# A change to a kernel

A Trainium2 kernel in Tile. Each change is traced through the code before it is run; then its result is given, and at the end why.

## The inputs

From the reference program:

~~~python
D_MODEL = 1024
BATCH = 1
SEQ = 512
DEPTH = 2
CHUNK = 64
N_META = 16
META_PAD = CHUNK - N_META
D_FF = 2816
LN_EPS = 1e-5
DEEPNORM_ALPHA = (2.0 * DEPTH) ** 0.25
DEEPNORM_BETA = (8.0 * DEPTH) ** -0.25
GDN_HEADS = 4
GDN_DK = 128
GDN_DV = 128
GDN_CONV = 4
RWKV_HEADS = 4
RWKV_HEAD = 64
RWKV_DECAY_RANK = 32
RWKV_A_RANK = 32
RWKV_GATE_RANK = 64
RWKV_LNX_EPS = 64e-5
RET_HEADS = 4
RET_DK = 32
RET_DV = 64
ROPE_BASE = 10000.0
D_A = GDN_HEADS * GDN_DV
D_B = RWKV_HEADS * RWKV_HEAD
D_C = RET_HEADS * RET_DV
D_MIX = D_A + D_B + D_C
GDN_QKV = 2 * GDN_HEADS * GDN_DK + GDN_HEADS * GDN_DV
D_A_IN = GDN_QKV + D_A + 2 * GDN_HEADS
D_B_IN = 3 * D_B + RWKV_DECAY_RANK + RWKV_A_RANK + RWKV_GATE_RANK
D_C_IN = 2 * RET_HEADS * RET_DK + 2 * D_C
D_IN = D_A_IN + D_B_IN + D_C_IN
GDN_SPLITS = (GDN_QKV, GDN_QKV + D_A, GDN_QKV + D_A + GDN_HEADS)
RET_SPLITS = (RET_HEADS * RET_DK, 2 * RET_HEADS * RET_DK, 2 * RET_HEADS * RET_DK + D_C)
~~~

The reference program's inputs, by name, type and shape:

~~~text
x: float32 [1, 512, 1024]
meta_tokens: float32 [16, 1024]
ln_g: float32 [2, 3, 1024]
ln_b: float32 [2, 3, 1024]
w_ff1_in: float32 [2, 1024, 5632]
w_ff1_out: float32 [2, 2816, 1024]
w_ff2_in: float32 [2, 1024, 5632]
w_ff2_out: float32 [2, 2816, 1024]
w_in: float32 [2, 1024, 3720]
w_out: float32 [2, 1024, 1024]
gdn_conv_w: float32 [2, 4, 1536]
gdn_a_log: float32 [2, 4]
gdn_dt_bias: float32 [2, 4]
gdn_norm_w: float32 [2, 128]
rwkv_mu: float32 [2, 896]
rwkv_w0: float32 [2, 256]
rwkv_w_up: float32 [2, 32, 256]
rwkv_a0: float32 [2, 256]
rwkv_a_up: float32 [2, 32, 256]
rwkv_g_up: float32 [2, 64, 256]
rwkv_k_k: float32 [2, 256]
rwkv_k_a: float32 [2, 256]
rwkv_r_k: float32 [2, 4, 64]
rwkv_lnx_g: float32 [2, 256]
rwkv_lnx_b: float32 [2, 256]
ret_norm_g: float32 [2, 256]
ret_norm_b: float32 [2, 256]
~~~

## The kernel

This version passes the check below. Parts that the changes do not touch are left out, as marked.

~~~python
import math
from contextlib import ExitStack
import numpy as np
import concourse.bass as bass
import concourse.tile as tile
from concourse import mybir
from concourse._compat import with_exitstack
F32 = mybir.dt.float32
F32R = mybir.dt.float32r
I32 = mybir.dt.int32
AF = mybir.ActivationFunctionType
ALU = mybir.AluOpType
PSUM = bass.MemoryType.PSUM
DRAM = bass.MemoryType.DRAM
L = 2
T = 528
NMAX = 272
NH = (272, 256)
T0 = (0, 272)
NF = 22
GROUPS = ((0, 8), (8, 8), (16, 6))
ALPHA = (2.0 * L) ** 0.25
LN_EPS = 1e-5
RSQRT = (-0.49999807, 0.375001003, -0.314047223, 0.273950612)
SUPERS = (
# ... lines 26 to 28 left out
LEVELS = (16, 32)
DECAY = -0.5 * math.exp(-0.5)
_C = {}
_n = 0
for _name, _w in (("id", 128), ("u2", 128), ("mneg", 64), ("lvl", 2 * 64), ("rm", 128), ("rm0", 32),
                  ("u", 128), ("rot", 128), ("b2", 128), ("hm", 4), ("bm", 2), ("g128", 4), ("g16", 4)):
    _C[_name] = (_n, _n + _w)
    _n += _w
NCST = _n
_P = {}
_n = 0
for _name, _w in (("lng", 24), ("lnb", 24), ("conv", 48), ("mu", 7), ("a0", 2), ("kk", 2), ("ka", 2), ("rk", 2),
                  ("lxg", 2), ("lxb", 2), ("rg", 2), ("rb", 2), ("nw", 1), ("dt", 4), ("al", 4)):
    _P[_name] = (_n, _n + _w)
    _n += _w
NPAR = _n
def bc(ap, axis, shape):
    return ap.unsqueeze(axis).to_broadcast(list(shape))
@with_exitstack
def body(ctx, tc, xT, w1i, w1o, w2i, w2o, win, wba, wout, par, wsm, wupx, cst, tab, out):
    nc = tc.nc
    V, A, G, PE = nc.vector, nc.scalar, nc.gpsimd, nc.tensor
    cp = ctx.enter_context(tc.tile_pool(name="const", bufs=1))
    pp = ctx.enter_context(tc.tile_pool(name="params", bufs=1))
    mid = ctx.enter_context(tc.tile_pool(name="mid", bufs=10))
    wr = ctx.enter_context(tc.tile_pool(name="wraw", bufs=4))
    wh = ctx.enter_context(tc.tile_pool(name="whl", bufs=3))
    wk = ctx.enter_context(tc.tile_pool(name="work", bufs=1))
    st = ctx.enter_context(tc.tile_pool(name="state", bufs=1))
    psA = ctx.enter_context(tc.tile_pool(name="psA", bufs=2, space=PSUM))
    psL = ctx.enter_context(tc.tile_pool(name="psL", bufs=1, space=PSUM))
    psB = ctx.enter_context(tc.tile_pool(name="psB", bufs=2, space=PSUM))
    psC = ctx.enter_context(tc.tile_pool(name="psC", bufs=3, space=PSUM))
    dr = ctx.enter_context(tc.tile_pool(name="dram", bufs=1, space=DRAM))
    RINGS = {
        "ws": (276, 5), "acc": (NMAX, 2), "dg": (NMAX, 2),
        "p2": (2 * NMAX, 12), "p1": (264, 11), "i2": (512, 5), "i1": (256, 2), "c2": (512, 2), "c1": (256, 2),
        "ti": (4, 16), "tp": (4, 18), "s6": (24, 2), "tf": (24, 10),
    }
    def ring(tag, *shape, name="t"):
        return wk.tile([128, *shape], F32, tag=tag, name=name, bufs=RINGS[tag][1])
    def TI(n, name="ti"):
        return ring("ti", n, name=name)
    def TP(n, name="tp"):
        return ring("tp", n, name=name)
    def TF(n, name="tf"):
        return ring("tf", n, name=name)
    def M8(dt=F32, name="m8"):
        return mid.tile([128, 8, NMAX], dt, tag="mid", name=name)
    def bank(pool, name="ps"):
        return pool.tile([128, 512], F32, tag="bank", name=name)
    C = cp.tile([128, NCST], F32, name="cst")
    def consts():
        nc.sync.dma_start(out=C, in_=cst)
        for l in range(L):
            S["par", l] = pp.tile([128, NPAR], F32, name=f"par{l}")
            nc.sync.dma_start(out=S["par", l], in_=par[l])
    cs = {k: C[:, a:b] for k, (a, b) in _C.items()}
    lvl = cs["lvl"].rearrange("p (l i) -> p l i", l=2)
    ones = cp.tile([128, 128], F32, name="ones")
    def tt(e, o, a, b, op):
        e.tensor_tensor(out=o, in0=a, in1=b, op=op)
    def stt(o, a, s, b, op0, op1):
        V.scalar_tensor_tensor(out=o, in0=a, scalar=s, in1=b, op0=op0, op1=op1)
    def ts(e, o, a, s1, op0, s2=None, op1=None):
        if s2 is None:
            e.tensor_scalar(out=o, in0=a, scalar1=s1, scalar2=None, op0=op0)
        else:
            e.tensor_scalar(out=o, in0=a, scalar1=s1, scalar2=s2, op0=op0, op1=op1)
    def act(o, a, f, **kw):
        A.activation(out=o, in_=a, func=f, **kw)
    def mm(o, l, r, start=True, stop=True):
        PE.matmul(o, lhsT=l, rhs=r, start=start, stop=stop)
    def rsqrt(v, n, rows=128, new=TI):
        t, y, p = (new(n, x)[:rows] for x in ("rt", "ry", "rp"))
        ts(V, y.bitcast(I32), v.bitcast(I32), -0.5, ALU.mult, float(0x5F3759DF), ALU.add)
        tt(V, t, y, y, ALU.mult)
        tt(V, t, t, v, ALU.mult)
        ts(V, p, t, -1.0, ALU.add, RSQRT[3], ALU.mult)
        ts(V, t, t, -1.0, ALU.add)
        for c in RSQRT[2::-1]:
            stt(p, p, c, t, ALU.add, ALU.mult)
        stt(y, p, 1.0, y, ALU.add, ALU.mult)
        return y
    def split(hi, lo, x, e=V):
        act(hi, x, AF.Copy)
        tt(e, lo, x, hi.bitcast(F32), ALU.subtract)
    def load_w(src, nk):
        raw = wr.tile([128, 1024], F32, tag="raw", name="raw")
        nc.sync.dma_start(out=raw[:, : nk * 128], in_=src)
        w = wh.tile([128, 2, 8, 128], F32R, tag="whl", name="whl")
        r3 = raw.rearrange("p (k c) -> p k c", k=8)
        for a in range(0, nk, 4):
            b = min(nk, a + 4)
            split(w[:, 0, a:b], w[:, 1, a:b], r3[:, a:b])
        return w
    def mm3(ps, w, x, nk, m=128, first=0):
        n = ps.shape[-1]
        i = 0
        for k in (*range(first, nk), *range(first)):
            for a, b in ((0, 0), (0, 1), (1, 0)):
                PE.matmul(ps, lhsT=w[:, a, k, :m], rhs=x[b][:, k, :n], start=(i == 0), stop=(i == 3 * nk - 1))
                i += 1
    S = {}
    nh, off = list(NH), [0, 0]
    def hv_(hf):
        return S["h", hf][:, :, : nh[hf]]
    def new_hl(hf):
        S["hl", hf] = (M8(F32R, "hi"), M8(F32R, "lo"))
        return S["hl", hf]
    def add_r(hf, m):
        hv = hv_(hf)
        if m == 0:
            S["acc", hf] = ring("acc", nh[hf], name="acc")
        elif m == 1:
            tt(G, S["acc", hf], hv[:, 0], hv[:, 1], ALU.add)
        else:
            tt(G, S["acc", hf], S["acc", hf], hv[:, m], ALU.add)
    def layer_norm(hf, l, j, last=False):
# ... lines 148 to 183 left out
        P = S["par", l]
        def g(i):
            return P[:, g0 + i: g0 + i + 1]
        def b(i):
            return P[:, b0 + i: b0 + i + 1]
        for k in range(0, 8, 2):
# ... lines 190 to 199 left out
            for i in (k, k + 1):
# ... lines 201 to 204 left out
                act(hv[:, i], hv[:, i], AF.Identity, bias=b(i))
    def ff_units(l, wi, wo, j, last=False):
        units = []
        def gate(f, fi):
            def run(hf, w):
                n = nh[hf]
                ps = bank(psA, "gate")[:, :n]
                mm3(ps, w, S["hl", hf], 8)
                t = ring("ws", n, name="tanh")
                act(t, ps, AF.Tanh, scale=0.5)
                m = ring("ws", n, name="m")
                stt(m, t, 1.0, ps, ALU.add, ALU.mult)
                S["m", hf] = m
            return (wi[l, 2 * f], 8, run)
        def up(f, fi):
            def run(hf, w):
                n = nh[hf]
                if fi == 0:
                    S["g", hf] = (M8(F32R, "ghi"), M8(F32R, "glo"))
                g = S["g", hf]
                ps = bank(psA, "up")[:, :n]
                mm3(ps, w, S["hl", hf], 8)
                m = S["m", hf]
                tt(V, m, m, ps, ALU.mult)
                split(g[0][:, fi, :n], g[1][:, fi, :n], m)
            return (wi[l, 2 * f + 1], 8, run)
        def outu(k0, gk, m, lastg):
            def run(hf, w):
                n = nh[hf]
                ps = bank(psA, "ffo")[:, :n]
                mm3(ps, w, S["g", hf], gk)
                hv = hv_(hf)[:, m]
                stt(hv, ps, 0.25 / ALPHA, hv, ALU.mult, ALU.add)
                if lastg and not (last and hf == 1 and m == 7):
                    add_r(hf, m)
            o = (k0 * 8 + m * gk) * 128 * 128
            return (wo[l, o: o + gk * 128 * 128].rearrange("(p c) -> p c", p=128), gk, run)
# ... lines 242 to 251 left out
        def split_x(hf, w):
            n, o = nh[hf], off[hf]
            unspill(hf)
            hl, hv = new_hl(hf), hv_(hf)
            for k in range(0, 8, 2):
                split(hl[0][:, k: k + 2, :n], hl[1][:, k: k + 2, :n], hv[:, k: k + 2])
            S["yl", hf] = (M8(F32R, "yhi"), M8(F32R, "ylo"))
            yl, y = S["yl", hf], S["rt", hf]
            S.pop(("vz", hf))
            for k in (6, 4):
                split(yl[0][:, k: k + 2, :n], yl[1][:, k: k + 2, :n], y[:, k: k + 2, o: o + n])
        def zy(i):
            def run(hf, w):
                n, o = nh[hf], off[hf]
                yl, y = S["yl", hf], S["rt", hf][:, i, o: o + n]
                ps = bank(psA, "z")[:, :n]
                mm3(ps, w, S["hl", hf], 8)
                z = ring("ws", n, name="zt")
                silu2(z, ps, n)
                stt(y, z, S["par2"][:, 7:8], y, ALU.mult, ALU.mult)
                split(yl[0][:, i, :n], yl[1][:, i, :n], y)
            return (win[l, 25 + i], 8, run)
        def split_y(hf, w):
            n, o = nh[hf], off[hf]
            w = slice(o, o + n)
            S["yl", hf] = hl = (M8(F32R, "yhi"), M8(F32R, "ylo"))
            y, vz = S.pop(("rt", hf)), S.pop(("vz", hf))
            for k in (6, 4, 0, 2):
                if k < 4:
                    tt(V, y[:, k: k + 2, w], y[:, k: k + 2, w], vz[:, k + 4: k + 6, w], ALU.mult)
                split(hl[0][:, k: k + 2, :n], hl[1][:, k: k + 2, :n], y[:, k: k + 2, w])
            unspill(hf)
# ... lines 284 to 289 left out
            def run(hf, w, m=m):
                n = nh[hf]
                ps = bank(psA, "out")[:, :n]
                if m == 0:
                    S.pop(("rt", hf), None)
                mm3(ps, w, S["yl", hf], 8, first=4)
                hv = hv_(hf)[:, m]
                stt(hv, ps, 1.0 / ALPHA, hv, ALU.mult, ALU.add)
                add_r(hf, m)
# ... lines 299 to 301 left out
    def run_half(units, hf):
        for src, nk, fn in units:
            fn(hf, load_w(src, nk) if src is not None else None)
    def silu2(dst, x, n, src=None):
        t = ring("ws", n, name="tanh")
        act(t, x, AF.Tanh, scale=0.5)
        stt(dst, t, 1.0, x, ALU.add, ALU.mult)
    def in_units(l):
        P = S["par"]
        units = []
        def keep(hf, name):
            if (name, hf) not in S:
                S[name, hf] = M8(name=name)
            return S[name, hf]
        halo = wk.tile([128, 19, 3], F32, tag="halo", name="halo", bufs=2)
        def ba():
            def run(hf, w):
                n = nh[hf]
                ps = bank(psA, "ba")[:16, :n]
                w, hl = S["wba"], S["hl", hf]
                for a in range(2):
                    for k in range(8):
                        PE.matmul(ps, lhsT=w[:, k], rhs=hl[a][:, k, :n], start=a + k == 0, stop=a + k == 8)
                t = ring("ws", n, name="baT")
                act(t[:16], ps, AF.Copy)
                gdn_gates(hf, t)
            return (None, 0, run)
# ... lines 329 to 403 left out
        def zz(i):
            def run(hf, w):
                n = nh[hf]
                ps = bank(psA, "z")[:, :n]
                mm3(ps, w, S["hl", hf], 8)
                z = ring("ws", n, name="zt")
                silu2(z, ps, n)
                act(keep(hf, "vz")[:, 4 + i, :n], z, AF.Copy, scale=S["par2"][:, 7:8])
            return (win[l, 25 + i], 8, run)
# ... lines 413 to 415 left out
    def inverse_base(dg, dw, nch, Cn):
        BS = 16
# ... lines 418 to 420 left out
        HS = nb * blk
        parts = nch * 8 * nb
        Mg, Am = dg["M"], dw["Am"]
        def M(c, h):
            r = slice(64 * c, 64 * c + Cn)
            return Mg[r, h] if h < 4 else Am[h % 2][r, 2 * c + (h - 4) // 2, :Cn]
        def at(t, off, ap):
            return bass.AP(tensor=t.tensor, offset=t.offset + off, ap=ap)
        key = "md" if nch == 2 else "md0"
        S["ix"] = 1 - S.get("ix", 0)
        md, xd = S[key, S["ix"]], S["xd", S["ix"]]
        for c in range(nch):
            r = slice(64 * c, 64 * c + Cn)
            o = c * 8 * HS
            nc.sync.dma_start(out=at(md, o, [[Cn, Cn], [HS, 4], [1, Cn]]), in_=Mg[r])
            for e in range(2):
                nc.sync.dma_start(out=at(md, o + (4 + e) * HS, [[Cn, Cn], [2 * HS, 2], [1, Cn]]),
                                  in_=Am[e][r, 2 * c: 2 * c + 2, :Cn])
        B = ring("i1", BS, BS, name="B")[:parts]
        nc.sync.dma_start(out=B, in_=at(md, 0, [[blk, parts], [Cn, BS], [1, BS]]))
        XB = ring("i2", 2, BS, BS, name="XB")[:parts]
        X0 = XB[:, 0]
        G.memset(X0, 0.0)
        G.memset(X0.rearrange("p j i -> p (j i)")[:, 0: BS * BS: BS + 1], 1.0)
        tmp = ring("i1", BS, BS, name="tmp")[:parts]
        for k in range(BS - 1, 0, -1):
            sh = (parts, k, BS - k)
            tt(V, tmp[:, :k, k:], bc(B[:, :k, k], 2, sh), bc(X0[:, k, k:], 1, sh), ALU.mult)
            tt(V, X0[:, :k, k:], X0[:, :k, k:], tmp[:, :k, k:], ALU.subtract)
        if nb == 1:
            X = ring("i2", 8, Cn, name="x0")
            xo = S["xd0", S["ix"]]
            nc.sync.dma_start(out=xo, in_=X0)
            nc.sync.dma_start(out=X[:n], in_=at(xo, 0, [[BS, BS], [BS * BS, 8], [1, BS]]))
            return M, X, None
        V.tensor_copy(XB[:, 1], X0.rearrange("p j i -> p i j"))
        for x in range(2):
            nc.sync.dma_start(out=at(xd, x * 16 * HS, [[blk, parts], [Cn, BS], [1, BS]]), in_=XB[:, x])
        X, Y = ring("i2", 8, 64, name="X"), ring("i2", 8, 64, name="Y")
        for x, t in ((1, Y), (0, X)):
            for c in range(nch):
                nc.sync.dma_start(out=t[64 * c: 64 * c + 64], in_=at(xd, (x * 16 + c * 8) * HS, [[Cn, Cn], [HS, 8], [1, Cn]]))
        return M, X, Y
    def inverse_levels(out, M, X, Y, nch):
        if Y is None:
            out["X"] = X
            return
        for li in (0, 1):
            mask = bc(lvl[:, li], 1, (128, 8, 64))
            def prod(f, name):
                p = bank(psB, name).rearrange("p (h i) -> p h i", h=8)
                for h in range(8):
                    for c in range(nch):
                        r = slice(64 * c, 64 * c + 64)
                        l_, r_ = f(r, c, h)
                        mm(p[r, h], l_, r_)
                return p
            pz = prod(lambda r, c, h: (M(c, h), Y[r, h]), "pz")
            Zt = ring("i2", 8, 64, name="Zt")
            tt(V, Zt, pz, mask, ALU.mult)
            yield
            px = prod(lambda r, c, h: (Zt[r, h], X[r, h]), "px")
            X2 = ring("i2", 8, 64, name="X")
            tt(V, X2, X, px, ALU.subtract)
            yield
            if li == 0:
                py = prod(lambda r, c, h: (X[r, h], Zt[r, h]), "py")
                Y2 = ring("i2", 8, 64, name="Y")
                tt(V, Y2, Y, py, ALU.subtract)
                Y = Y2
                yield
            X = X2
        out["X"] = X
    def gdn_gates(hf, baT):
        P = S["par"]
        sup = SUPERS[hf]
        ns = len(sup)
        N4 = ns * 4
        bat = TF(ns * 8, "bat")
        b3 = bat.rearrange("p (s j) -> p s j", s=ns)
        G.memset(bat, 0.0)
        pt = bank(psB, "pba")
        for i, (s, n, _, _, _) in enumerate(sup):
            PE.transpose(pt[:n, 16 * i: 16 * i + 16], baT[:16, s: s + n], cs["id"][:16, :16])
            V.tensor_copy(b3[:n, i], pt[:n, 16 * i: 16 * i + 8])
            tt(V, b3[:n, i], b3[:n, i], pt[:n, 16 * i + 8: 16 * i + 16], ALU.add)
        def v4(t):
            return t.rearrange("p (s j) -> p s j", s=ns)
        beta = wk.tile([128, 16], F32, tag="beta", name="beta", bufs=2)[:, :N4]
        act(v4(beta), b3[:, :, 0:4], AF.Exp, scale=-1.0)
        ts(V, beta, beta, 1.0, ALU.add)
        V.reciprocal(out=beta, in_=beta)
        ax, e, s_, s2, p = (TF(N4, "sp") for _ in range(5))
        dt = P[:, _P["dt"][0]: _P["dt"][1]]
        tt(V, v4(ax), b3[:, :, 4:8], bc(dt, 1, (128, ns, 4)), ALU.add)
        act(e, ax, AF.Abs)
        act(e, e, AF.Exp, scale=-1.0)
        ts(V, s_, e, 2.0, ALU.add)
        V.reciprocal(out=s_, in_=s_)
        tt(V, s_, s_, e, ALU.mult)
        tt(V, s2, s_, s_, ALU.mult)
        ts(V, p, s2, 1.0 / 13, ALU.mult)
        for d in (11, 9, 7, 5, 3):
            stt(p, p, 1.0 / d, s2, ALU.add, ALU.mult)
        stt(p, p, 1.0, s_, ALU.add, ALU.mult)
        ts(V, ax, ax, 0.0, ALU.max)
        stt(ax, p, 2.0, ax, ALU.mult, ALU.add)
        g = TF(N4, "g")
        tt(V, v4(g), v4(ax), bc(S["nega"], 1, (128, ns, 4)), ALU.mult)
        pg = bank(psB, "pg")
        mm(pg[:, :N4], cs["u2"], g)
        Gt = wk.tile([128, 32], F32, tag="G", name="G", bufs=2)
        V.tensor_copy(Gt[:, :N4], pg[:, :N4])
        V.tensor_copy(Gt[:, 16: 16 + N4], g)
        S["beta", hf] = v4(beta)
        S["G", hf] = v4(Gt[:, :N4])
        S["g_", hf] = v4(Gt[:, 16: 16 + N4])
    def gdn_pre(hf, si, d, pool):
        s, n, nch, Cn, _ = SUPERS[hf][si]
        qk = S["qk", hf].rearrange("p (h j) t -> p h j t", j=2)
        ro = lambda c: 64 * c
        g, Gt, beta = S["g_", hf][:n, si], S["G", hf][:, si], S["beta", hf][:n, si]
        def f4(ap, w):
            return ap.rearrange("p (h i) -> p h i", h=4)
        gU = ring("p2", 4, n, name="gU")
        tt(G, gU[:n], bc(cs["u2"][:n, :n], 1, (n, 4, n)), bc(g, 2, (n, 4, n)), ALU.mult)
        pG = bank(pool, "pG")[:, : 4 * n].rearrange("p (h i) -> p h i", h=4)
        mm(pG, ones[:n], gU[:n])
        eG = ring("p2", 4, n, name="eG")
        act(eG, pG, AF.Exp)
        dec = ring("p1", 4, Cn, name="dec")
        kf = TP(4, "kf")
        for c in range(nch):
            r = slice(ro(c), ro(c) + Cn)
            tt(V, dec[r], pG[r, :, c * Cn: c * Cn + Cn], bc(Gt[r], 2, (Cn, 4, Cn)), ALU.subtract)
            tt(V, kf[r], pG[r, :, c * Cn + Cn - 1], Gt[r], ALU.subtract)
        act(kf[:n], kf[:n], AF.Exp)
        tt(G, dec[:n], dec[:n], bc(cs["mneg"][:n, :Cn], 1, (n, 4, Cn)), ALU.add)
        act(dec[:n], dec[:n], AF.Exp)
        gl = wk.tile([128, 2, 4], F32, tag="gl", name="gl", bufs=2)
        for c in range(nch):
            G.tensor_copy(gl[:, c], eG[:, :, c * Cn + Cn - 1])
        yield
        nk, nq = TP(4, "nk"), TP(4, "nq")
        pq = bank(pool, "pq").rearrange("p (h d) -> p h d", h=4)
        kd = ring("p2", 4, 128, name="kd")
        for h in range(4):
            PE.transpose(pq[:n, h], qk[:, h, 1, s: s + n], cs["id"])
        for h in range(4):
            act(kd[:n, h], pq[:n, h], AF.Square, accum_out=nq[:n, h: h + 1])
        yield
        pk = bank(pool, "pk").rearrange("p (h d) -> p h d", h=4)
        for h in range(4):
            PE.transpose(pk[:n, h], qk[:, h, 0, s: s + n], cs["id"])
        for h in range(4):
            act(kd[:n, h], pk[:n, h], AF.Square, accum_out=nk[:n, h: h + 1])
        yield
        ts(V, nk[:n], nk[:n], 4e-6, ALU.add)
        ts(V, nq[:n], nq[:n], 4e-6, ALU.add, 1e-5 * 128, ALU.mult)
        rk = rsqrt(nk[:n], 4, n, new=TP)
        sk, D = TP(4, "sk"), TP(4, "D")
        stt(sk[:n], nk[:n], 0.5, rk, ALU.mult, ALU.mult)
        tt(V, D[:n], rk, rk, ALU.mult)
        tt(V, D[:n], D[:n], beta, ALU.mult)
        tt(V, kd[:n], pk[:n], bc(kf[:n], 2, (n, 4, 128)), ALU.mult)
        pv = bank(pool, "pv").rearrange("p (h d) -> p h d", h=4)
        for h in range(4):
            PE.transpose(pv[:n, h], S["vz", hf][:, h, s: s + n], cs["id"])
        vs = S["vz", hf][:, 0:4, s: s + n] if n == 128 else ring("p2", 4, 128, name="vs")
        tt(V, vs[:n], pv[:n], bc(sk[:n], 2, (n, 4, 128)), ALU.mult)
        yield
        pA = bank(pool, "pA")[:, : 8 * Cn].rearrange("p (h j i) -> p h j i", h=4, j=2)
        for h in range(4):
            for c in range(nch):
                cc = slice(s + c * Cn, s + c * Cn + Cn)
                mm(pA[ro(c): ro(c) + Cn, h], qk[:, h, 0, cc], qk[:, h, :, cc])
        qeT, keT = qk[:, :, 1, s: s + n], qk[:, :, 0, s: s + n]
        if si or hf:
            tt(G, qeT, qeT, eG, ALU.mult)
            tt(G, keT, keT, eG, ALU.mult)
        dD, M, qd = ring("p1", 4, Cn, name="dD"), ring("p1", 4, Cn, name="M"), ring("p1", 4, Cn, name="qd")
        tt(G, dD[:n], dec[:n], bc(D[:n], 2, (n, 4, Cn)), ALU.mult)
        tt(V, qd[:n], pA[:n, :, 1], dec[:n], ALU.mult)
        tt(V, M[:n], pA[:n, :, 0], dD[:n], ALU.mult)
        d.update(M=M, qd=qd, vs=vs, kd=kd, qeT=qeT, keT=keT, gl=gl, D=D, nq=nq)
        yield
    def gdn_chain(hf, si, d):
        s, n, nch, Cn, _ = SUPERS[hf][si]
        vh, on = ring("c2", 4, 128, name="vh"), ring("c2", 4, 128, name="on")
        d["on"], d["vh"] = on, vh
        for c in range(nch):
            r = slice(64 * c, 64 * c + Cn)
            cc = slice(c * Cn, c * Cn + Cn)
            Sg, first = S["Sg"], not (hf or si)
            R = d["vs"]
            if not first:
                pks = bank(psC, "pks").rearrange("p (h d) -> p h d", h=4)
                for h in range(4):
                    mm(pks[r, h], d["keT"][:, h, cc], Sg[:, h])
                tt(V, R[r], R[r], pks[r], ALU.subtract)
            yield
            pvh = bank(psC, "pvh").rearrange("p (h d) -> p h d", h=4)
            for h in range(4):
                mm(pvh[r, h], d["X"][r, h], R[r, h])
            po = bank(psC, "po").rearrange("p (h d) -> p h d", h=4)
            if not first:
                for h in range(4):
                    mm(po[r, h], d["qeT"][:, h, cc], Sg[:, h], h == 0, False)
            tt(V, vh[r], pvh[r], bc(d["D"][r], 2, (Cn, 4, 128)), ALU.mult)
            yield
            pS = bank(psC, "pS").rearrange("p (h d) -> p h d", h=4)
            for h in range(4):
                mm(pS[:, h], d["kd"][r, h], vh[r, h])
            for h in range(4):
                mm(po[r, h], d["qd"][r, h], vh[r, h], first, first or h == 3)
            if first:
                act(Sg, pS, AF.Copy)
            else:
                for h in range(4):
                    stt(Sg[:, h], Sg[:, h], d["gl"][:, c, h: h + 1], pS[:, h], ALU.mult, ALU.add)
            act(on[r], po[r], AF.Copy)
            yield
    def gdn_post(hf, si, d):
        s, n, _, _, _ = SUPERS[hf][si]
        on, ss, sq = d["on"], TI(4, "ss"), d["vh"]
        for h in range(4):
            act(sq[:n, h], on[:n, h], AF.Square, accum_out=ss[:n, h: h + 1])
        stt(ss[:n], ss[:n], 1.0 / 128, d["nq"][:n], ALU.mult, ALU.add)
        rs = rsqrt(ss[:n], 4, n)
        tt(V, on[:n], on[:n], bc(rs, 2, (n, 4, 128)), ALU.mult)
        yield
        pt = bank(psC, "pot")[:, : 4 * n].rearrange("p (h t) -> p h t", h=4)
        for h in range(4):
            PE.transpose(pt[:, h], on[:n, h], cs["id"][:n, :n])
        act(S["rt", hf][:, 0:4, s: s + n], pt, AF.Copy)
        yield
    def head_norm(py, n, eps, small="ti", big="c1"):
        st6 = ring("s6", 24, name="st6")
        s6 = st6.rearrange("p (h j) -> p h j", h=4)
# ... lines 660 to 674 left out
    def rwkv_pre(hf, si, d, pool):
        s, n, nch, Cn, w = SUPERS[hf][si]
# ... lines 677 to 681 left out
        def pc(ap):
            return ap.rearrange("p j (c t) -> p j c t", c=nch)
        def two(name, wide=n):
            return ring("p1", 2, wide, name=name)
# ... lines 686 to 701 left out
        act(iP, pL, AF.Exp, scale=-DECAY)
# ... lines 703 to 720 left out
        V.reciprocal(out=rec, in_=rec)
# ... lines 722 to 735 left out
        pcm = wk.tile([128, 2, 2, 2], F32, tag="pcm", name="pcm", bufs=2)
# ... lines 737 to 749 left out
        Am = []
# ... lines 751 to 753 left out
        pA = [bank(pool, "pAr")[:w2, : nch * 4 * Cn].rearrange("p (q i) -> p q i", q=2 * nch) for _ in range(2)]
# ... lines 755 to 764 left out
        UV = ring("p2", nch, 256, name="UV")
# ... lines 766 to 782 left out
        d.update(Am=Am, UV=UV, bkt=bkt, kr=kr, pcm=pcm, bv=bv)
        yield
    def rwkv_chain(hf, si, d):
        s, n, nch, Cn, w = SUPERS[hf][si]
        w2 = 2 * w
        Am, UV, kr, bkt = d["Am"], d["UV"], d["kr"], d["bkt"]
        yv = ring("c1", 4, 64, name="yv")
        d["yv"] = yv
        for c in range(nch):
            r = slice(64 * c, 64 * c + Cn)
            vr = slice(w, w + Cn) if c == 0 else slice(0, Cn)
            Sb, first = S["Sr"], not (hf or si)
            pR = bank(psC, "pR")[:, :256]
            for j in range(2):
                if not first:
                    mm(pR[r, 128 * j: 128 * j + 128], kr[:, j, c, 0], Sb[:, j], True, False)
                for e in range(2):
                    h = 2 * j + e
                    mm(pR[r, 64 * h: 64 * h + 64], Am[e][vr, 2 * c + j, :Cn], UV[vr, c, 64 * h: 64 * h + 64],
                       first, first or e == 1)
            R = ring("c1", 256, name="R")
            act(R[r], pR[r], AF.Copy)
            yield
            pu = bank(psC, "pu")[:, :256]
            for h in range(4):
                mm(pu[r, 64 * h: 64 * h + 64], d["X"][r, 4 + h], R[r, 64 * h: 64 * h + 64])
            py = bank(psC, "pyr")[:, :256].rearrange("p (h d) -> p h d", h=4)
            if not first:
                for j in range(2):
                    mm(py[r, 2 * j: 2 * j + 2].rearrange("p h d -> p (h d)"), kr[:, j, c, 1], Sb[:, j], j == 0, False)
            act(UV[r, c], pu[r], AF.Copy, scale=-1.0)
            yield
            pS = bank(psC, "pSr")[:, :256].rearrange("p (j d) -> p j d", j=2)
            for j in range(2):
                mm(pS[:, j], bkt[:w2, 2 * c + j], UV[:w2, c, 128 * j: 128 * j + 128])
            for j in range(2):
                for e in range(2):
                    h = 2 * j + e
                    mm(py[r, h], Am[e][:w2, 2 * c + j, Cn: 2 * Cn], UV[:w2, c, 64 * h: 64 * h + 64],
                       first, first or h == 3)
            pc4 = bc(d["pcm"][:, c].rearrange("p j e -> p (j e)"), 2, (128, 4, 64))
            S24 = Sb.rearrange("p j (e d) -> p (j e) d", e=2)
            if not first:
                tt(V, Sb, Sb, pS, ALU.add)
                tt(V, S24, S24, pc4, ALU.mult)
            else:
                tt(V, S24, pS.rearrange("p j (e d) -> p (j e) d", e=2), pc4, ALU.mult)
            act(yv[r], py[r], AF.Copy)
            yield
    def rwkv_post(hf, si, d):
        s, n, _, _, _ = SUPERS[hf][si]
# ... lines 834 to 850 left out
        pg = bank(psC, "pgate")[:, : 2 * n].rearrange("p (j t) -> p j t", j=2)
# ... lines 852 to 856 left out
        s, n, _, _, _ = SUPERS[hf][si]
# ... lines 858 to 862 left out
        pA = bank(psB, "pAt")[:, : 4 * n].rearrange("p (h t) -> p h t", h=4)
# ... lines 864 to 872 left out
        Sb, first = S["St"], not (hf or si)
        py = bank(psB, "pyt2")[:, :256].rearrange("p (h d) -> p h d", h=4)
# ... lines 875 to 878 left out
        pS = bank(psB, "pSt")[:, :256].rearrange("p (h d) -> p h d", h=4)
# ... lines 880 to 896 left out
    def load_params(l):
        P = S["par"] = S["par", l]
        S["wsm"] = pp.tile([128, 256], F32, name="wsm")
        nc.sync.dma_start(out=S["wsm"], in_=wsm[l])
        S["wupx"] = pp.tile([33, 256], F32, name="wupx")
        nc.sync.dma_start(out=S["wupx"], in_=wupx[l])
        raw = ring("dg", 8, 8, name="wbaraw")
        nc.sync.dma_start(out=raw, in_=wba[l])
        w = pp.tile([128, 8, 16], F32R, name="wba")
        split(w[:, :, 0:8], w[:, :, 8:16], raw)
        S["wba"] = w
        Q = pp.tile([128, 22], F32, name=f"par2{l}")
        def col(name, i=0, n=None):
            a, b = _P[name]
            return P[:, a + i: (b if n is None else a + i + n)]
        ts(G, Q[:, 0:7], col("mu"), -1.0, ALU.mult, 1.0, ALU.add)
        for at, name in ((7, "nw"), (8, "a0"), (10, "ka"), (14, "lxg"), (16, "lxb"), (18, "rg"), (20, "rb")):
# ... lines 914 to 917 left out
        na = pp.tile([128, 4], F32, name="nega")
# ... lines 919 to 921 left out
        rk2 = pp.tile([128, 2, 128], F32, name="rk2")
# ... lines 923 to 925 left out
    def scratch():
        HS64 = 64 * 64 + 64
        zero = M8(name="zero").rearrange("p k t -> p (k t)")[:, :520]
        G.memset(zero, 0.0)
        for i in range(2):
            S["md", i] = dr.tile([16, HS64], F32, name=f"md{i}")
            S["xd", i] = dr.tile([128, 1040], F32, name=f"xd{i}")
            S["md0", i] = dr.tile([8, 256], F32, name=f"md0{i}")
            S["xd0", i] = dr.tile([8, 256], F32, name=f"xd0{i}")
            S["hd", i] = dr.tile([128, 8, NH[i]], F32, name=f"hd{i}")
            for j in range(2):
                nc.sync.dma_start(out=S["xd", i][:, 520 * j: 520 * j + 520], in_=zero)
    def load_x(hf):
        S["h", hf] = M8(name="h")
        hl = new_hl(hf)
        for k in range(0, 8, 2):
            nc.sync.dma_start(out=hv_(hf)[:, k: k + 2], in_=xT[:, k: k + 2, T0[hf]: T0[hf] + nh[hf]])
            split(hl[0][:, k: k + 2, : nh[hf]], hl[1][:, k: k + 2, : nh[hf]], hv_(hf)[:, k: k + 2])
    def spill(hf):
        nc.sync.dma_start(out=S["hd", hf][:, :, off[hf]:], in_=hv_(hf))
    def unspill(hf):
        S["h", hf] = M8(name="h")
        nc.sync.dma_start(out=hv_(hf), in_=S["hd", hf][:, :, off[hf]:])
    def turns(*gens):
        gens = list(gens)
        while gens:
            for g in list(gens):
                try:
                    next(g)
                except StopIteration:
                    gens.remove(g)
            yield
    def drain(g):
        for _ in g:
            pass
    def mixer(hf):
        ns = len(SUPERS[hf])
        D = [{} for _ in range(ns)]
        def pre(si, pool=psB):
            g, r = D[si].setdefault("g", {}), D[si].setdefault("r", {})
            yield from turns(gdn_pre(hf, si, g, pool), rwkv_pre(hf, si, r, pool))
        def base(si):
            _, _, nch, Cn, _ = SUPERS[hf][si]
            D[si]["inv"] = inverse_base(D[si]["g"], D[si]["r"], nch, Cn)
            yield
        def levels(si):
            d = D[si]
            yield from inverse_levels(d, *d.pop("inv"), SUPERS[hf][si][2])
            d["g"]["X"] = d["r"]["X"] = d["X"]
        def chain(si):
            yield from turns(gdn_chain(hf, si, D[si]["g"]), rwkv_chain(hf, si, D[si]["r"]))
        def post(si):
            yield from turns(gdn_post(hf, si, D[si]["g"]), rwkv_post(hf, si, D[si]["r"]))
        def seq(*gens):
            for g in gens:
                yield from g
        if ns == 3:
            drain(turns(seq(pre(0, psC), base(0), levels(0)), seq(pre(1), base(1))))
            drain(turns(chain(0), pre(2)))
            drain(seq(levels(1)))
# ... lines 986 to 995 left out
    def go(seq):
        for x in seq:
            if callable(x):
                x()
            else:
                run_half([x[0]], x[1])
    def of(units, hf):
        return [(x, hf) for x in units]
    def mix(a, b):
        o, i, j = [], 0, 0
        while i < len(a) or j < len(b):
            if j == len(b) or (i < len(a) and i * len(b) <= j * len(a)):
                o.append(a[i])
                i += 1
            else:
                o.append(b[j])
                j += 1
        return o
    def warm_up():
        G.memset(ones, 1.0)
        p = bank(psL, "warm")
        for i in range(12):
            mm(p[:, :128], ones, ones)
    for l in range(L):
# ... lines 1020 to 1031 left out
        S["Sg"] = st.tile([128, 4, 128], F32, name="Sg")
        S["Sr"] = st.tile([128, 2, 128], F32, name="Sr")
        S["St"] = st.tile([128, 4, 64], F32, name="St")
# ... lines 1035 to 1079 left out
        else:
            ah, c2 = 46, 56
            go(of(v[n:ah], 0) + of(uob, 1) + of(v[ah:c2], 0) + of(v[:c2], 1) + of(v[c2:], 0) + of(v[c2:], 1))
def _consts():
    c = np.zeros((128, NCST), np.float32)
    def put(name, a):
        lo, hi = _C[name]
        c[: a.shape[0], lo:hi] = a
    i = np.arange(128)
    j64 = i % 64
    put("id", np.eye(128))
    put("u2", (i[:, None] <= i[None, :]) & (i[:, None] // 64 == i[None, :] // 64))
    k = np.arange(64)
    put("mneg", np.where(j64[:, None] <= k[None, :], 0.0, -1e30))
    lv = np.zeros((128, 2, 64))
    for li, s in enumerate(LEVELS):
        lv[:, li] = (j64[:, None] // (2 * s) == k[None, :] // (2 * s)) & (j64[:, None] // s % 2 == 1) & (k[None, :] // s % 2 == 0)
    put("lvl", lv.reshape(128, -1))
    put("rm", np.concatenate([j64[:, None] < k[None, :], j64[:, None] <= k[None, :]], 1))
    r0, k16 = np.arange(64) % 32, np.arange(16)
    put("rm0", np.concatenate([r0[:, None] < k16[None, :], r0[:, None] <= k16[None, :]], 1))
    put("u", i[:, None] <= i[None, :])
    rot = np.zeros((128, 128))
    for h in range(4):
# ... lines 1104 to 1121 left out
    for hf in range(2):
        for s, n, _, _, _ in SUPERS[hf]:
# ... lines 1124 to 1132 left out
def _arrays(inp):
    f = np.float32
    D, FF = 1024, 2816
# ... lines 1136 to 1138 left out
    def cols(w):
        l, K, n = w.shape
        return w.reshape(l, K // 128, 128, n // 128, 128).transpose(0, 3, 2, 1, 4).reshape(l, n // 128, 128, K)
    def ffin(w):
        g, u = cols(w[:, :, :FF]), cols(w[:, :, FF:])
        return np.stack([g, u], 2).reshape(L, 2 * NF, 128, D)
    def ffout(w):
        t = w.reshape(L, NF, 128, 8, 128)
        parts = [t[:, k0: k0 + gk].transpose(0, 3, 2, 1, 4).reshape(L, -1) for k0, gk in GROUPS]
        return np.concatenate(parts, 1)
# ... lines 1149 to 1154 left out
    p = np.zeros((L, 128, NPAR), f)
    def put(name, v):
        lo, hi = _P[name]
        p[:, :, lo:hi] = v
    def along(v):
        return v.reshape(L, -1, 128).transpose(0, 2, 1)
# ... lines 1161 to 1176 left out
_ORDER = ("xT", "w1i", "w1o", "w2i", "w2o", "win", "wba", "wout", "par", "wsm", "wupx", "cst", "tab")
def kernel(**inputs):
    import concourse.bacc as bacc
    from concourse.bass_utils import run_bass_kernel_spmd
    arrays = _arrays({k: np.asarray(v) for k, v in inputs.items()})
    nc = bacc.Bacc("TRN2", target_bir_lowering=False, num_devices=1)
    aps = [nc.dram_tensor(k, arrays[k].shape, F32, kind="ExternalInput").ap() for k in _ORDER]
    out = nc.dram_tensor("out", (128, 8, 512), F32, kind="ExternalOutput").ap()
    with tile.TileContext(nc, schedule_with_timeline_sim=True) as tc:
        body(tc, *aps, out)
    r = run_bass_kernel_spmd(nc, [{k: arrays[k] for k in _ORDER}], core_ids=[0])
    o = r.results[0]["out"]
    return np.ascontiguousarray(o.transpose(2, 1, 0).reshape(1, 512, 1024))
~~~

## The check

Each version is built for the chip and then run in the instruction-level simulator with its race detector on. The run must end, and the outputs must be finite and agree with the reference within bounds. A version can fail by a data race, a semaphore race, a deadlock, NaN or inf, wrong values, a read of memory that it has not written, or a refusal by the build. The simulator fills memory that was never written with NaN and refuses most reads of bytes that still belong to an earlier tile. Tile gives a tile its slot at its first write; tiles of one tag take their slots in the order in which the code first writes them, while other ready work may be reordered; a deadlock over slots is found when the kernel is built.

## Change 1, to the kernel above

~~~diff
--- before.py
+++ after.py
@@ -30,7 +30,7 @@
 DECAY = -0.5 * math.exp(-0.5)
 _C = {}
 _n = 0
-for _name, _w in (("id", 128), ("u2", 128), ("mneg", 64), ("lvl", 2 * 64), ("rm", 128), ("rm0", 32),
+for _name, _w in (("id", 128), ("u2", 128), ("mneg", 128), ("lvl", 2 * 64), ("rm", 128), ("rm0", 32),
                   ("u", 128), ("rot", 128), ("b2", 128), ("hm", 4), ("bm", 2), ("g128", 4), ("g16", 4)):
     _C[_name] = (_n, _n + _w)
     _n += _w
@@ -51,7 +51,7 @@
     cp = ctx.enter_context(tc.tile_pool(name="const", bufs=1))
     pp = ctx.enter_context(tc.tile_pool(name="params", bufs=1))
     mid = ctx.enter_context(tc.tile_pool(name="mid", bufs=10))
-    wr = ctx.enter_context(tc.tile_pool(name="wraw", bufs=4))
+    wr = ctx.enter_context(tc.tile_pool(name="wraw", bufs=3))
     wh = ctx.enter_context(tc.tile_pool(name="whl", bufs=3))
     wk = ctx.enter_context(tc.tile_pool(name="work", bufs=1))
     st = ctx.enter_context(tc.tile_pool(name="state", bufs=1))
@@ -62,7 +62,7 @@
     dr = ctx.enter_context(tc.tile_pool(name="dram", bufs=1, space=DRAM))
     RINGS = {
         "ws": (276, 5), "acc": (NMAX, 2), "dg": (NMAX, 2),
-        "p2": (2 * NMAX, 12), "p1": (264, 11), "i2": (512, 5), "i1": (256, 2), "c2": (512, 2), "c1": (256, 2),
+        "p2": (2 * NMAX, 15), "p1": (264, 8), "i2": (512, 5), "xr": (256, 2), "i1": (256, 2), "c2": (512, 2), "c1": (256, 2),
         "ti": (4, 16), "tp": (4, 18), "s6": (24, 2), "tf": (24, 10),
     }
     def ring(tag, *shape, name="t"):
@@ -423,7 +423,7 @@
         Mg, Am = dg["M"], dw["Am"]
         def M(c, h):
             r = slice(64 * c, 64 * c + Cn)
-            return Mg[r, h] if h < 4 else Am[h % 2][r, 2 * c + (h - 4) // 2, :Cn]
+            return Mg[r, h, 64 * c: 64 * c + Cn] if h < 4 else Am[h % 2][r, 2 * c + (h - 4) // 2, :Cn]
         def at(t, off, ap):
             return bass.AP(tensor=t.tensor, offset=t.offset + off, ap=ap)
         key = "md" if nch == 2 else "md0"
@@ -432,7 +432,7 @@
         for c in range(nch):
             r = slice(64 * c, 64 * c + Cn)
             o = c * 8 * HS
-            nc.sync.dma_start(out=at(md, o, [[Cn, Cn], [HS, 4], [1, Cn]]), in_=Mg[r])
+            nc.sync.dma_start(out=at(md, o, [[Cn, Cn], [HS, 4], [1, Cn]]), in_=Mg[r, :, 64 * c: 64 * c + Cn])
             for e in range(2):
                 nc.sync.dma_start(out=at(md, o + (4 + e) * HS, [[Cn, Cn], [2 * HS, 2], [1, Cn]]),
                                   in_=Am[e][r, 2 * c: 2 * c + 2, :Cn])
@@ -463,14 +463,15 @@
         return M, X, Y
     def inverse_levels(out, M, X, Y, nch):
         if Y is None:
-            out["X"] = X
+            out["X"] = X[:, 0:4], X[:, 4:8]
             return
+        lo, up = slice(0, 64), slice(64, 128)
         for li in (0, 1):
             mask = bc(lvl[:, li], 1, (128, 8, 64))
-            def prod(f, name):
+            def prod(f, name, cs_=range(nch), hs=range(8)):
                 p = bank(psB, name).rearrange("p (h i) -> p h i", h=8)
-                for h in range(8):
-                    for c in range(nch):
+                for h in hs:
+                    for c in cs_:
                         r = slice(64 * c, 64 * c + 64)
                         l_, r_ = f(r, c, h)
                         mm(p[r, h], l_, r_)
@@ -480,17 +481,34 @@
             tt(V, Zt, pz, mask, ALU.mult)
             yield
             px = prod(lambda r, c, h: (Zt[r, h], X[r, h]), "px")
-            X2 = ring("i2", 8, 64, name="X")
-            tt(V, X2, X, px, ALU.subtract)
-            yield
             if li == 0:
+                X2 = ring("i2", 8, 64, name="X")
+                tt(V, X2, X, px, ALU.subtract)
+                yield
                 py = prod(lambda r, c, h: (X[r, h], Zt[r, h]), "py")
                 Y2 = ring("i2", 8, 64, name="Y")
                 tt(V, Y2, Y, py, ALU.subtract)
-                Y = Y2
+                X, Y = X2, Y2
                 yield
-            X = X2
-        out["X"] = X
+        Xg, Xr = out["g"]["M"], ring("xr", 4, 64, name="Xr")
+        for r in (up, lo):
+            tt(V, Xg[r, :, r], X[r, 0:4], px[r, 0:4], ALU.subtract)
+        tt(V, Xr, X[:, 4:8], px[:, 4:8], ALU.subtract)
+        py = prod(lambda r, c, h: (X[r, h], Zt[r, h]), "py", (0,), range(4))
+        Y2 = Z2 = ring("i1", 4, 64, name="YZ")
+        tt(V, Y2[lo], Y[lo, 0:4], py[lo, 0:4], ALU.subtract)
+        yield
+        pz = bank(psB, "pz2").rearrange("p (h i) -> p h i", h=8)
+        for h in range(4):
+            mm(pz[up, h], Xg[lo, h, up], Y2[lo, h])
+        act(Z2[up], pz[up, 0:4], AF.Copy)
+        yield
+        px = bank(psB, "px2").rearrange("p (h i) -> p h i", h=8)
+        for h in range(4):
+            mm(px[lo, h], Z2[up, h], Xg[up, h, up])
+        act(Xg[lo, :, up], px[lo, 0:4], AF.Copy, scale=-1.0)
+        yield
+        out["X"] = Xg, Xr
     def gdn_gates(hf, baT):
         P = S["par"]
         sup = SUPERS[hf]
@@ -528,7 +546,7 @@
         g = TF(N4, "g")
         tt(V, v4(g), v4(ax), bc(S["nega"], 1, (128, ns, 4)), ALU.mult)
         pg = bank(psB, "pg")
-        mm(pg[:, :N4], cs["u2"], g)
+        mm(pg[:, :N4], cs["u"], g)
         Gt = wk.tile([128, 32], F32, tag="G", name="G", bufs=2)
         V.tensor_copy(Gt[:, :N4], pg[:, :N4])
         V.tensor_copy(Gt[:, 16: 16 + N4], g)
@@ -538,28 +556,23 @@
     def gdn_pre(hf, si, d, pool):
         s, n, nch, Cn, _ = SUPERS[hf][si]
         qk = S["qk", hf].rearrange("p (h j) t -> p h j t", j=2)
-        ro = lambda c: 64 * c
         g, Gt, beta = S["g_", hf][:n, si], S["G", hf][:, si], S["beta", hf][:n, si]
         def f4(ap, w):
             return ap.rearrange("p (h i) -> p h i", h=4)
         gU = ring("p2", 4, n, name="gU")
-        tt(G, gU[:n], bc(cs["u2"][:n, :n], 1, (n, 4, n)), bc(g, 2, (n, 4, n)), ALU.mult)
+        tt(G, gU[:n], bc(cs["u"][:n, :n], 1, (n, 4, n)), bc(g, 2, (n, 4, n)), ALU.mult)
         pG = bank(pool, "pG")[:, : 4 * n].rearrange("p (h i) -> p h i", h=4)
         mm(pG, ones[:n], gU[:n])
         eG = ring("p2", 4, n, name="eG")
         act(eG, pG, AF.Exp)
-        dec = ring("p1", 4, Cn, name="dec")
-        kf = TP(4, "kf")
-        for c in range(nch):
-            r = slice(ro(c), ro(c) + Cn)
-            tt(V, dec[r], pG[r, :, c * Cn: c * Cn + Cn], bc(Gt[r], 2, (Cn, 4, Cn)), ALU.subtract)
-            tt(V, kf[r], pG[r, :, c * Cn + Cn - 1], Gt[r], ALU.subtract)
+        dec, kf = gU, TP(4, "kf")
+        tt(V, dec[:n], pG[:n], bc(Gt[:n], 2, (n, 4, n)), ALU.subtract)
+        tt(V, kf[:n], pG[:n, :, n - 1], Gt[:n], ALU.subtract)
         act(kf[:n], kf[:n], AF.Exp)
-        tt(G, dec[:n], dec[:n], bc(cs["mneg"][:n, :Cn], 1, (n, 4, Cn)), ALU.add)
+        tt(G, dec[:n], dec[:n], bc(cs["mneg"][:n, :n], 1, (n, 4, n)), ALU.add)
         act(dec[:n], dec[:n], AF.Exp)
-        gl = wk.tile([128, 2, 4], F32, tag="gl", name="gl", bufs=2)
-        for c in range(nch):
-            G.tensor_copy(gl[:, c], eG[:, :, c * Cn + Cn - 1])
+        gl = wk.tile([128, 4], F32, tag="gl", name="gl", bufs=2)
+        G.tensor_copy(gl, eG[:, :, n - 1])
         yield
         nk, nq = TP(4, "nk"), TP(4, "nq")
         pq = bank(pool, "pq").rearrange("p (h d) -> p h d", h=4)
@@ -589,57 +602,54 @@
         vs = S["vz", hf][:, 0:4, s: s + n] if n == 128 else ring("p2", 4, 128, name="vs")
         tt(V, vs[:n], pv[:n], bc(sk[:n], 2, (n, 4, 128)), ALU.mult)
         yield
-        pA = bank(pool, "pA")[:, : 8 * Cn].rearrange("p (h j i) -> p h j i", h=4, j=2)
-        for h in range(4):
-            for c in range(nch):
-                cc = slice(s + c * Cn, s + c * Cn + Cn)
-                mm(pA[ro(c): ro(c) + Cn, h], qk[:, h, 0, cc], qk[:, h, :, cc])
+        pA = [bank(pool, "pA")[:, : 4 * n].rearrange("p (h j i) -> p h j i", h=2, j=2) for _ in range(2)]
+        for h in range(4):
+            mm(pA[h // 2][:n, h % 2], qk[:, h, 0, s: s + n], qk[:, h, :, s: s + n])
         qeT, keT = qk[:, :, 1, s: s + n], qk[:, :, 0, s: s + n]
         if si or hf:
             tt(G, qeT, qeT, eG, ALU.mult)
             tt(G, keT, keT, eG, ALU.mult)
-        dD, M, qd = ring("p1", 4, Cn, name="dD"), ring("p1", 4, Cn, name="M"), ring("p1", 4, Cn, name="qd")
-        tt(G, dD[:n], dec[:n], bc(D[:n], 2, (n, 4, Cn)), ALU.mult)
-        tt(V, qd[:n], pA[:n, :, 1], dec[:n], ALU.mult)
-        tt(V, M[:n], pA[:n, :, 0], dD[:n], ALU.mult)
+        M, qd = ring("p2", 4, n, name="M"), dec
+        tt(G, M[:n], dec[:n], bc(D[:n], 2, (n, 4, n)), ALU.mult)
+        for j in range(2):
+            h2 = slice(2 * j, 2 * j + 2)
+            tt(V, M[:n, h2], pA[j][:n, :, 0], M[:n, h2], ALU.mult)
+            tt(V, qd[:n, h2], pA[j][:n, :, 1], dec[:n, h2], ALU.mult)
         d.update(M=M, qd=qd, vs=vs, kd=kd, qeT=qeT, keT=keT, gl=gl, D=D, nq=nq)
         yield
     def gdn_chain(hf, si, d):
         s, n, nch, Cn, _ = SUPERS[hf][si]
         vh, on = ring("c2", 4, 128, name="vh"), ring("c2", 4, 128, name="on")
         d["on"], d["vh"] = on, vh
-        for c in range(nch):
-            r = slice(64 * c, 64 * c + Cn)
-            cc = slice(c * Cn, c * Cn + Cn)
-            Sg, first = S["Sg"], not (hf or si)
-            R = d["vs"]
-            if not first:
-                pks = bank(psC, "pks").rearrange("p (h d) -> p h d", h=4)
-                for h in range(4):
-                    mm(pks[r, h], d["keT"][:, h, cc], Sg[:, h])
-                tt(V, R[r], R[r], pks[r], ALU.subtract)
-            yield
-            pvh = bank(psC, "pvh").rearrange("p (h d) -> p h d", h=4)
+        Sg, first = S["Sg"], not (hf or si)
+        R = d["vs"]
+        if not first:
+            pks = bank(psC, "pks").rearrange("p (h d) -> p h d", h=4)
             for h in range(4):
-                mm(pvh[r, h], d["X"][r, h], R[r, h])
-            po = bank(psC, "po").rearrange("p (h d) -> p h d", h=4)
-            if not first:
-                for h in range(4):
-                    mm(po[r, h], d["qeT"][:, h, cc], Sg[:, h], h == 0, False)
-            tt(V, vh[r], pvh[r], bc(d["D"][r], 2, (Cn, 4, 128)), ALU.mult)
-            yield
-            pS = bank(psC, "pS").rearrange("p (h d) -> p h d", h=4)
+                mm(pks[:n, h], d["keT"][:, h], Sg[:, h])
+            tt(V, R[:n], R[:n], pks[:n], ALU.subtract)
+        yield
+        pvh = bank(psC, "pvh").rearrange("p (h d) -> p h d", h=4)
+        for h in range(4):
+            mm(pvh[:n, h], d["X"][:n, h], R[:n, h])
+        po = bank(psC, "po").rearrange("p (h d) -> p h d", h=4)
+        if not first:
             for h in range(4):
-                mm(pS[:, h], d["kd"][r, h], vh[r, h])
+                mm(po[:n, h], d["qeT"][:, h], Sg[:, h], h == 0, False)
+        tt(V, vh[:n], pvh[:n], bc(d["D"][:n], 2, (n, 4, 128)), ALU.mult)
+        yield
+        pS = bank(psC, "pS").rearrange("p (h d) -> p h d", h=4)
+        for h in range(4):
+            mm(pS[:, h], d["kd"][:n, h], vh[:n, h])
+        for h in range(4):
+            mm(po[:n, h], d["qd"][:n, h], vh[:n, h], first, first or h == 3)
+        if first:
+            act(Sg, pS, AF.Copy)
+        else:
             for h in range(4):
-                mm(po[r, h], d["qd"][r, h], vh[r, h], first, first or h == 3)
-            if first:
-                act(Sg, pS, AF.Copy)
-            else:
-                for h in range(4):
-                    stt(Sg[:, h], Sg[:, h], d["gl"][:, c, h: h + 1], pS[:, h], ALU.mult, ALU.add)
-            act(on[r], po[r], AF.Copy)
-            yield
+                stt(Sg[:, h], Sg[:, h], d["gl"][:, h: h + 1], pS[:, h], ALU.mult, ALU.add)
+        act(on[:n], po[:n], AF.Copy)
+        yield
     def gdn_post(hf, si, d):
         s, n, _, _, _ = SUPERS[hf][si]
         on, ss, sq = d["on"], TI(4, "ss"), d["vh"]
@@ -805,7 +815,7 @@
             yield
             pu = bank(psC, "pu")[:, :256]
             for h in range(4):
-                mm(pu[r, 64 * h: 64 * h + 64], d["X"][r, 4 + h], R[r, 64 * h: 64 * h + 64])
+                mm(pu[r, 64 * h: 64 * h + 64], d["X"][r, h], R[r, 64 * h: 64 * h + 64])
             py = bank(psC, "pyr")[:, :256].rearrange("p (h d) -> p h d", h=4)
             if not first:
                 for j in range(2):
@@ -971,7 +981,7 @@
         def levels(si):
             d = D[si]
             yield from inverse_levels(d, *d.pop("inv"), SUPERS[hf][si][2])
-            d["g"]["X"] = d["r"]["X"] = d["X"]
+            d["g"]["X"], d["r"]["X"] = d["X"]
         def chain(si):
             yield from turns(gdn_chain(hf, si, D[si]["g"]), rwkv_chain(hf, si, D[si]["r"]))
         def post(si):
@@ -1090,7 +1100,7 @@
     put("id", np.eye(128))
     put("u2", (i[:, None] <= i[None, :]) & (i[:, None] // 64 == i[None, :] // 64))
     k = np.arange(64)
-    put("mneg", np.where(j64[:, None] <= k[None, :], 0.0, -1e30))
+    put("mneg", np.where(i[:, None] <= i[None, :], 0.0, -1e30))
     lv = np.zeros((128, 2, 64))
     for li, s in enumerate(LEVELS):
         lv[:, li] = (j64[:, None] // (2 * s) == k[None, :] // (2 * s)) & (j64[:, None] // s % 2 == 1) & (k[None, :] // s % 2 == 0)
~~~

### Trace

1. The hunks, in order.
 - `_C["mneg"]`: 64 to 128 columns.
 - `wraw`: 4 to 3 buffers.
 - `RINGS`: `p2` 12 to 15, `p1` 11 to 8, new `xr` (256, 2).
 - `inverse_base`: `M(c,h)` and the DMA source take diagonal blocks of a 128-wide `Mg`.
 - `inverse_levels`: a tuple result; the last level writes into `out["g"]["M"]`; a new `xr` tile takes heads 4-7; new `i1` and `psB` tiles join two 64-blocks.
 - `gdn_gates`: `u2` becomes `u`.
 - `gdn_pre`: `dec` shares `gU`, `gl` is [128,4], `pA` is two banks, `M` moves to `p2`, `qd` shares `dec`.
 - `gdn_chain`: the chunk loop goes.
 - `rwkv_chain`: `d["X"][r, h]`. `levels` unpacks a tuple. `_consts` fills the 128-wide mask.

2. Constants. `put("mneg", ...)` now gives (128,128), and the slot is `_w` = 128, so the assignment fits. Later entries move with `_n`, and `cs` is taken from `_C`. `u` is `i <= i'` over 128 rows, so `mm(pg, u, g)` is a running sum over the whole super. For the 16-row super, rows 0-15 sum only rows at or above themselves, so the rows past n do not enter. The definitions agree.

3. Space. Visible changes: `p2` +3·2176 = +6528, `p1` -3·1056 = -3168, `xr` +2048, `wraw` -4096, constants +256. That is +1568 B. Visible tiles in the new version:
 - `mid` 87040, `wraw` 12288, `whl` 24576;
 - `p2` 32640, `p1` 8448, `i2` 10240, `xr` 2048, `i1` 2048, `c2` 4096, `c1` 2048;
 - `ws` 5600, `acc` and `dg` 4352, small rings about 2240;
 - constants about 4800, parameters about 4832, state 4096, halo and gates about 1024.

 These add to about 212,416 B, against roughly 208 KiB = 212,992. The Trainium skill's SBUF page gives that usable figure as approximate. Parts of the pools' users are left out, so the exact total cannot be formed. The visible part fits narrowly, and a small risk of refusal stays.

4. `gdn_pre`, n = 128. `gU` is [128,4,128]. `mm(pG, ones[:n], gU[:n])` writes 512 fp32, one bank. Does `dec = gU` destroy an operand still in use? `tt(V, dec[:n], pG[:n], ...)` needs `pG`, which needs the matmul that read `gU`; the accesses are on one tile, so Tile orders them. The masked half may hold positive differences, but -1e30 is added before `Exp`, giving 0. No infinity arises there.

5. `gl` takes `eG[:, :, n - 1]`. `ones[:n]` has 128 columns, so `pG` and `eG` cover all 128 partitions even for n = 16. `d["gl"][:, h: h + 1]` is [128,1]. The shapes close.

6. `pA`. Head h goes to bank h//2, half h%2, with 2n = 256 columns; each bank gets two closed groups. By the Trainium skill's PSUM page a starting matmul clears bits, not data, so the second head leaves the first one's result. `psB` has 2 slots and `psC` 3. Could the pair starve? `pv` is freed by the `vs` multiply and `pk` by `kd`, neither needing a later bank. Readers of the pair need `M`, `dec` and `D`. `G` touches only SBUF in `tt(G, M[:n], dec...)`.

 Then `M` is multiplied in place, and `qd` overwrites `dec` after the `G` read of `dec`, a tracked dependency. For n = 16 each bank uses 64 columns.

7. `inverse_base`. For c = 1 the source is `Mg[64:128, :, 64:128]`, [64,4,64], matching `[[Cn,Cn],[HS,4],[1,Cn]]`. For n = 16 it is [16,4,16]. `M(c,h)` picks the same blocks. Off-diagonal `Mg[lo,:,up]` is not touched.

8. Level loop. At li = 0, `X2` is made, `py` uses the old `X`, then `X, Y = X2, Y2`. At li = 1 the loop ends with `px`, `Zt`, `X`, `Y` bound. `Xg[r,:,r]` overwrites diagonal blocks; their last readers are the DMA and `pz` at li = 1, both earlier on the same tile. `py` with `(0,), range(4)` writes partitions 0-63, heads 0-3, exactly what `Y2[lo]` reads.

9. Joining blocks. With upper form [[A,B],[0,C]], the wanted corner is -A⁻¹BC⁻¹.
 - `mm(pz[up,h], Xg[lo,h,up], Y2[lo,h])` gives BᵀA⁻ᵀ, since `Y2` holds A⁻ᵀ.
 - `mm(px[lo,h], Z2[up,h], Xg[up,h,up])` gives A⁻¹BC⁻¹.
 - The copy with scale -1.0 stores the corner, after `pz2` read B.

 Is `Xg[up,:,lo]` zero? `dec` is exp of about -1e30 there, 0, times finite `D` and `pA`. So the lower corner is 0.

 `Y2[lo]` and `Z2[up]` share one [128,4,64] `i1` tile, disjoint halves, each written before its read. Each matmul's two inputs share a start partition, 0 or 64; outputs start at 64 and 0, legal tile positions.

10. `gdn_chain`. `keT[:, h]` is [128,n] and `Sg[:, h]` [128,128], so `pks[:n]` is right. Non-first `po`: h = 0 starts, h = 1..3 find cleared bits and overwrite disjoint columns; the later `qd` matmuls add. Unstarted columns cannot keep old bits, because M = 128 covers all four quadrants. For the first super each head starts alone on 16 rows. `kd` decays to row n-1 and `Sg` by `gl` at n-1, consistent with one 128 chunk.

11. Tuple results. In the 16-row case `X[:, 0:4], X[:, 4:8]`; `rwkv_chain` reads `d["X"][r, h]`, h = 0..3, the RWKV half. In the 64 case `Xr` is [128,4,64] from `X[:, 4:8]`. The index change and the split agree.

12. Slots. `i2` no longer keeps a final X of 128-row supers; `xr` has 2 for one per super, and the 16-row super uses none. `i1`'s `YZ` dies with `px2`. `p1` loses four tiles per super (`dec`, `dD`, `M`, `qd`) and three slots.

 `p2` gains two long-lived tiles per super: `gU` as `qd`, and `M` as `Xg`, beside `kd`. Visible holders for two 128-row supers: `gU`, `kd`, `M`, `UV` = 8, plus `eG` briefly. `Am`, `kr` and `bkt` are also held until the chain, but their tags are left out; if all four tiles are `p2`, two supers would need 16 against 15. A wait there would be fatal only if `levels(1)`, `chain(1)` could not run ahead. Those lines of `rwkv_pre` and `mixer` are left out, so this stays an open possibility.

13. Weighing. The algebra, operand placement and write-before-read order close in steps 4-11. The riskiest new access is `act(Xg[lo, :, up], px[lo, 0:4], ...)`, overwriting B; it closes because `mm(pz[up, h], Xg[lo, h, up], Y2[lo, h])` comes first on that tile and feeds it. What remains is slot pressure on `p2`, a possible deadlock, then the narrow space. Neither is established by a printed line, so the forecast is a pass.

Verdict before the run: it passes the check (chance of passing: 71 in 100).

### Result

The version passed the check. It also gave the right result on a Trainium2 chip.

## Why change 1 passed

A near version deadlocked:

~~~text
DeadlockException: Deadlock detected!
Tile wsm_13108 (needed by I-13109, InstDMACopy from kernel.py::912) is waiting for a slot of tag 'wsm' (without tag= or offset=, a tile's tag is its name) of pool 'params' (bufs=1); all of that tag's slots are held by wsm_251.
Tile Xg_19885 (needed by I-19887, InstMemset from kernel.py::494) is waiting for a slot of tag 'xg' of pool 'work' (bufs=2); all of that tag's slots are held by Xg_10173, Xg_9974.
Tile Zt_9898 (needed by I-9899, InstTensorTensor from kernel.py::90) is waiting for a slot of tag 'i2' of pool 'work' (bufs=4); all of that tag's slots are held by X_9824, X_9875, Y_9825, Y_9876.
[cut]
~~~

From that version to this one:

~~~diff
--- before.py
+++ after.py
@@ -63,5 +63,5 @@
     RINGS = {
         "ws": (276, 5), "acc": (NMAX, 2), "dg": (NMAX, 2),
-        "p2": (2 * NMAX, 14), "p1": (264, 8), "i2": (512, 4), "xg": (512, 2), "xr": (256, 2), "i1": (256, 2), "c2": (512, 2), "c1": (256, 2),
+        "p2": (2 * NMAX, 15), "p1": (264, 8), "i2": (512, 5), "xr": (256, 2), "i1": (256, 2), "c2": (512, 2), "c1": (256, 2),
         "ti": (4, 16), "tp": (4, 18), "s6": (24, 2), "tf": (24, 10),
     }
@@ -491,17 +491,15 @@
                 X, Y = X2, Y2
                 yield
-        Xg, Xr = ring("xg", 4, 128, name="Xg"), ring("xr", 4, 64, name="Xr")
-        G.memset(Xg[up, :, 0:64], 0.0)
+        Xg, Xr = out["g"]["M"], ring("xr", 4, 64, name="Xr")
         for r in (up, lo):
             tt(V, Xg[r, :, r], X[r, 0:4], px[r, 0:4], ALU.subtract)
         tt(V, Xr, X[:, 4:8], px[:, 4:8], ALU.subtract)
         py = prod(lambda r, c, h: (X[r, h], Zt[r, h]), "py", (0,), range(4))
-        Y2 = ring("i2", 4, 64, name="Y")
+        Y2 = Z2 = ring("i1", 4, 64, name="YZ")
         tt(V, Y2[lo], Y[lo, 0:4], py[lo, 0:4], ALU.subtract)
         yield
         pz = bank(psB, "pz2").rearrange("p (h i) -> p h i", h=8)
         for h in range(4):
-            mm(pz[up, h], out["g"]["M"][lo, h, up], Y2[lo, h])
-        Z2 = ring("i2", 4, 64, name="Zt")
+            mm(pz[up, h], Xg[lo, h, up], Y2[lo, h])
         act(Z2[up], pz[up, 0:4], AF.Copy)
         yield
~~~

The place most likely to break was the slot supply of the rings while two 128-row supers are in flight. Each call of `inverse_base` for such a super leaves an `X` and a `Y` in `i2` until `inverse_levels` has used them. The branch of `mixer` for two supers is in the left-out lines.

In the near version `i2` had 4 slots. The message shows `Zt_9898` waiting while `X_9824, X_9875, Y_9825, Y_9876` hold all four: two X/Y pairs, one from each of two calls of `inverse_base`. The pairs' numbers lie 51 apart, the length of one pass of it, and `Zt_9898` follows the second `Y` by four DMAs, the `pz` bank and its 16 matmuls, so both calls were traced directly before `levels`. `pz` needs a `Zt` beside them, so a fifth tile must fit. The rule comes from the message: a first write waits when every slot of its tag is held by a live tile.

Here `"i2": (512, 5)` supplies that fifth slot. In the order of the code `X2` is written while `X`, `Y` and `Zt` are still to be read, which would make six with both pairs held; but `py` reads only `X` and `Zt`, so its matmuls can be reordered ahead of the waiting write of `X2`, which then finds the slot of `Zt` free. The corner scratch leaves `i2` for `Y2 = Z2 = ring("i1", 4, 64, name="YZ")`, and the joined inverse goes into `out["g"]["M"]` instead of a separate `xg` tile. The message's `Xg_19885` line, waiting on `Xg_10173, Xg_9974`, and its `wsm` line are likely downstream waits. Which of the changed lines alone would suffice was not run.

The in-place result is sound: `pz2` reads B from `Xg[lo, h, up]` before `act(Xg[lo, :, up], ...)` overwrites it, and the masked lower corner is zero.

The trace in hindsight. The algebra of steps 8 and 9 carried the forecast. Step 12 touched the real risk but closed `i2` with "no longer keeps a final X", without counting two X/Y pairs plus `Zt`, five against five slots, and then `X2`; it spent its doubt on `p2`.



Steps 3 and 12 rested partly on left-out lines. The pass settles the `p2` and space doubts for the build.

To carry over. When a change re-tags or resizes rings, count for each tag the tiles that two interleaved supers hold at once plus the next one needed, against its slots.
